# Choosing the PSUM pool for output-projection accumulators interleaved with the attention steps

A Trainium2 kernel in Tile, reviewed for correctness before it was run.

## The reference

~~~python
import math
import jax, jax.numpy as jnp
from jax import lax
import numpy as np
D_MODEL = 1024
BATCH = 1
SEQ = 1024
DEPTH = 1
GRID_W = 64
CTX_LEN = 256
EPS = 1e-6
NA_HEADS = 8
HEAD_DIM = 64
NA_WIDTH = NA_HEADS * HEAD_DIM
NA_ROWS = 8
NA_COLS = 16
ROPE_THETA = 10000.0
SSD_HEADS = 8
SSD_HEAD_DIM = 64
SSD_WIDTH = SSD_HEADS * SSD_HEAD_DIM
SSD_GROUPS = 2
SSD_STATE = 128
SSD_CONV = 3
SSD_CHUNK = 128
GN = SSD_GROUPS * SSD_STATE
XBC_WIDTH = SSD_WIDTH + 2 * GN
MIX_WIDTH = NA_WIDTH + SSD_WIDTH
IN_WIDTH = 3 * NA_WIDTH + SSD_WIDTH + XBC_WIDTH + 2 * SSD_HEADS
D_FF = 2816
FFN_CONV = 3
kernel_name = "hymba_na_ssd_convglu_prefix_dit"
def rms_norm(x, w):
    xf = x.astype(jnp.float32)
    y = xf * lax.rsqrt(jnp.mean(xf * xf, axis=-1, keepdims=True) + EPS)
    return (y * w.astype(jnp.float32)).astype(x.dtype)
def modulate(h, shift, scale):
    return h * (1.0 + scale) + shift
def flip(t):
    return jnp.flip(t, axis=1)
def depthwise_conv(x, w, b):
    k, ch = w.shape
    y = lax.conv_general_dilated(
        x, w[:, None, :].astype(x.dtype), window_strides=(1,),
        padding=[(k // 2, k // 2)], dimension_numbers=("NWC", "WIO", "NWC"),
        feature_group_count=ch)
    return y + b
def axial_rope(x, row_pos, col_pos):
    n_freq = x.shape[-1] // 4
    freqs = ROPE_THETA ** (-jnp.arange(n_freq, dtype=jnp.float32) / n_freq)
    ang = jnp.concatenate([row_pos[:, None] * freqs, col_pos[:, None] * freqs], axis=-1)
    cos = jnp.cos(ang)[None, :, None, :]
    sin = jnp.sin(ang)[None, :, None, :]
    x1, x2 = jnp.split(x.astype(jnp.float32), 2, axis=-1)
    return jnp.concatenate([x1 * cos - x2 * sin, x1 * sin + x2 * cos], axis=-1).astype(x.dtype)
def neighbourhood_attention(q, k, v, k_ctx, v_ctx, rpb, rows):
    bsz, s, nh, dh = q.shape
    kh = min(NA_ROWS, rows)
    scale = dh ** -0.5
    qg = q.reshape(bsz, rows, GRID_W, nh, dh)
    kg = k.reshape(bsz, rows, GRID_W, nh, dh)
    vg = v.reshape(bsz, rows, GRID_W, nh, dh)
    col = np.arange(GRID_W)
    col_start = np.clip(col - NA_COLS // 2, 0, GRID_W - NA_COLS)
    col_idx = col_start[:, None] + np.arange(NA_COLS)
    dc = col_idx - col[:, None] + (NA_COLS - 1)
    n_loc = kh * NA_COLS
    def row_block(r):
        rs = jnp.clip(r - kh // 2, 0, rows - kh)
        k_win = lax.dynamic_slice_in_dim(kg, rs, kh, axis=1)[:, :, col_idx]
        v_win = lax.dynamic_slice_in_dim(vg, rs, kh, axis=1)[:, :, col_idx]
        q_r = lax.dynamic_index_in_dim(qg, r, axis=1, keepdims=False)
        dr = rs + jnp.arange(kh) - r + (NA_ROWS - 1)
        bias = rpb[:, dr[None, :, None], dc[:, None, :]]
        s_loc = jnp.einsum("bwhd,brwkhd->bhwrk", q_r, k_win) * scale + bias
        s_ctx = jnp.einsum("bwhd,bchd->bhwc", q_r, k_ctx) * scale
        scores = jnp.concatenate([s_loc.reshape(bsz, nh, GRID_W, n_loc), s_ctx], axis=-1)
        p = jax.nn.softmax(scores.astype(jnp.float32), axis=-1).astype(v.dtype)
        p_loc = p[..., :n_loc].reshape(bsz, nh, GRID_W, kh, NA_COLS)
        return (jnp.einsum("bhwrk,brwkhd->bwhd", p_loc, v_win)
                + jnp.einsum("bhwc,bchd->bwhd", p[..., n_loc:], v_ctx))
    out = lax.map(row_block, jnp.arange(rows))
    return out.transpose(1, 0, 2, 3, 4).reshape(bsz, s, nh * dh)
def context_attention(q, k, v):
    bsz, lc, nh, dh = q.shape
    s = jnp.einsum("bqhd,bkhd->bhqk", q, k) * dh ** -0.5
    p = jax.nn.softmax(s.astype(jnp.float32), axis=-1).astype(v.dtype)
    return jnp.einsum("bhqk,bkhd->bqhd", p, v).reshape(bsz, lc, nh * dh)
def ssd_prep(p_xbc_dt, conv_w, conv_b, dt_bias):
    bsz, l, _ = p_xbc_dt.shape
    xbc = jax.nn.silu(depthwise_conv(p_xbc_dt[..., :XBC_WIDTH], conv_w, conv_b))
    xs = xbc[..., :SSD_WIDTH].reshape(bsz, l, SSD_HEADS, SSD_HEAD_DIM)
    bm = xbc[..., SSD_WIDTH:SSD_WIDTH + GN].reshape(bsz, l, SSD_GROUPS, SSD_STATE)
    cm = xbc[..., SSD_WIDTH + GN:].reshape(bsz, l, SSD_GROUPS, SSD_STATE)
    dt_raw = p_xbc_dt[..., XBC_WIDTH:].reshape(bsz, l, 2, SSD_HEADS).astype(jnp.float32)
    dt = jax.nn.softplus(dt_raw + dt_bias.astype(jnp.float32))
    return xs, bm, cm, dt
def ssd_chunked(xs, dt, a, bm, cm, h0):
    bsz, l, nh, hp = xs.shape
    g, n = bm.shape[2], bm.shape[3]
    e = nh // g
    q = SSD_CHUNK
    nc = l // q
    xc = xs.reshape(bsz, nc, q, g, e, hp)
    bc = bm.reshape(bsz, nc, q, g, n)
    cc = cm.reshape(bsz, nc, q, g, n)
    dtc = dt.reshape(bsz, nc, q, g, e)
    cum = jnp.cumsum(dtc * a.reshape(g, e), axis=2)
    seg = cum[:, :, :, None] - cum[:, :, None, :]
    lower = np.tril(np.ones((q, q), dtype=bool))[:, :, None, None]
    decay = jnp.exp(jnp.where(lower, seg, -jnp.inf))
    cb = jnp.einsum("bcign,bcjgn->bcijg", cc, bc)
    m = cb[..., None] * decay * dtc[:, :, None]
    y_diag = jnp.einsum("bcijge,bcjgep->bcigep", m, xc)
    w_end = jnp.exp(cum[:, :, -1:] - cum) * dtc
    states = jnp.einsum("bcjgn,bcjge,bcjgep->bcgepn", bc, w_end, xc)
    chunk_decay = jnp.exp(cum[:, :, -1])
    def step(h, inp):
        dec, st = inp
        return h * dec[..., None, None] + st, h
    h_final, h_in = lax.scan(step, h0.reshape(bsz, g, e, hp, n).astype(states.dtype),
                             (jnp.moveaxis(chunk_decay, 1, 0), jnp.moveaxis(states, 1, 0)))
    h_in = jnp.moveaxis(h_in, 0, 1)
    y_off = jnp.einsum("bcign,bcgepn,bcige->bcigep", cc, h_in, jnp.exp(cum))
    return (y_diag + y_off).reshape(bsz, l, nh, hp), h_final.reshape(bsz, nh, hp, n)
def ssd_final_state(xs, dt, a, bm):
    bsz, l, nh, hp = xs.shape
    g, n = bm.shape[2], bm.shape[3]
    e = nh // g
    cum = jnp.cumsum(dt * a, axis=1)
    w = (jnp.exp(cum[:, -1:] - cum) * dt).reshape(bsz, l, g, e)
    h = jnp.einsum("blgn,blge,blgep->bgepn", bm, w, xs.reshape(bsz, l, g, e, hp))
    return h.reshape(bsz, nh, hp, n)
def ssd_bidirectional(z, xs, bm, cm, dt, a, d_skip, norm_w, h0_fwd, h0_bwd):
    y_f, h_f = ssd_chunked(xs, dt[..., 0, :], a[0], bm, cm, h0_fwd)
    y_b, h_b = ssd_chunked(flip(xs), flip(dt[..., 1, :]), a[1], flip(bm), flip(cm), h0_bwd)
    y = y_f + flip(y_b) + d_skip[:, None] * xs
    bsz, l = xs.shape[:2]
    y = y.reshape(bsz, l, SSD_WIDTH) * jax.nn.silu(z)
    return rms_norm(y, norm_w), h_f, h_b
def conv_glu(h, w_up, conv_w, conv_b, w_down):
    gate, val = jnp.split(h @ w_up, 2, axis=-1)
    gate = depthwise_conv(gate, conv_w, conv_b)
    return (jax.nn.silu(gate) * val) @ w_down
def hybrid_layer(x, ctx, c, c_ctx, ada_w, ada_b, norm1_w, w_in, rpb, ssd_conv_w, ssd_conv_b,
                 dt_bias, a_log, ssd_d, ssd_norm_w, w_out, norm2_w, ffn_w_up, ffn_conv_w,
                 ffn_conv_b, ffn_w_down, rows, row_pos, col_pos, update_ctx):
    bsz, s, _ = x.shape
    lc = ctx.shape[1]
    mod = (jax.nn.silu(c) @ ada_w + ada_b)[:, None, :]
    mod_c = (jax.nn.silu(c_ctx) @ ada_w + ada_b)[None, None, :]
    sh1, sc1, g1, sh2, sc2, g2 = jnp.split(mod, 6, axis=-1)
    sh1c, sc1c, g1c, sh2c, sc2c, g2c = jnp.split(mod_c, 6, axis=-1)
    a = -jnp.exp(a_log.astype(jnp.float32))
    h = modulate(rms_norm(x, norm1_w), sh1, sc1)
    hc = modulate(rms_norm(ctx, norm1_w), sh1c, sc1c)
    p = h @ w_in
    col_ssd = 3 * NA_WIDTH + SSD_WIDTH
    if update_ctx:
        pc = hc @ w_in
        qc = pc[..., :NA_WIDTH].reshape(bsz, lc, NA_HEADS, HEAD_DIM)
        kvc = pc[..., NA_WIDTH:3 * NA_WIDTH]
        zc = pc[..., 3 * NA_WIDTH:col_ssd]
        sc_in = pc[..., col_ssd:]
    else:
        kvc = hc @ w_in[:, NA_WIDTH:3 * NA_WIDTH]
        sc_in = hc @ w_in[:, col_ssd:]
    kc = kvc[..., :NA_WIDTH].reshape(bsz, lc, NA_HEADS, HEAD_DIM)
    vc = kvc[..., NA_WIDTH:].reshape(bsz, lc, NA_HEADS, HEAD_DIM)
    q = axial_rope(p[..., :NA_WIDTH].reshape(bsz, s, NA_HEADS, HEAD_DIM), row_pos, col_pos)
    k = axial_rope(p[..., NA_WIDTH:2 * NA_WIDTH].reshape(bsz, s, NA_HEADS, HEAD_DIM), row_pos, col_pos)
    v = p[..., 2 * NA_WIDTH:3 * NA_WIDTH].reshape(bsz, s, NA_HEADS, HEAD_DIM)
    attn = neighbourhood_attention(q, k, v, kc, vc, rpb, rows)
    xs_c, bm_c, cm_c, dt_c = ssd_prep(sc_in, ssd_conv_w, ssd_conv_b, dt_bias)
    if update_ctx:
        zero = jnp.zeros((bsz, SSD_HEADS, SSD_HEAD_DIM, SSD_STATE), jnp.float32)
        y_c, h_fwd, h_bwd = ssd_bidirectional(zc, xs_c, bm_c, cm_c, dt_c, a, ssd_d, ssd_norm_w, zero, zero)
    else:
        h_fwd = ssd_final_state(xs_c, dt_c[..., 0, :], a[0], bm_c)
        h_bwd = ssd_final_state(flip(xs_c), flip(dt_c[..., 1, :]), a[1], flip(bm_c))
    xs, bm, cm, dt = ssd_prep(p[..., col_ssd:], ssd_conv_w, ssd_conv_b, dt_bias)
    y_ssd, _, _ = ssd_bidirectional(p[..., 3 * NA_WIDTH:col_ssd], xs, bm, cm, dt, a, ssd_d,
                                    ssd_norm_w, h_fwd, h_bwd)
    x = x + g1 * (jnp.concatenate([attn, y_ssd], axis=-1) @ w_out)
    x = x + g2 * conv_glu(modulate(rms_norm(x, norm2_w), sh2, sc2), ffn_w_up, ffn_conv_w, ffn_conv_b, ffn_w_down)
    if update_ctx:
        attn_c = context_attention(qc, kc, vc)
        ctx = ctx + g1c * (jnp.concatenate([attn_c, y_c], axis=-1) @ w_out)
        ctx = ctx + g2c * conv_glu(modulate(rms_norm(ctx, norm2_w), sh2c, sc2c), ffn_w_up, ffn_conv_w, ffn_conv_b, ffn_w_down)
    return x, ctx
def setup_inputs(seed: int = 0) -> dict:
    key = jax.random.key(seed)
    ks = jax.random.split(key, 24)
    f32 = jnp.float32
    def nrm(k, shape, s):
        return s * jax.random.normal(k, shape, f32)
    dt0 = jnp.exp(jax.random.uniform(ks[11], (DEPTH, 2, SSD_HEADS), f32, math.log(1e-3), math.log(1e-1)))
    return {
        "x": nrm(ks[0], (BATCH, SEQ, D_MODEL), 1.0),
        "c": nrm(ks[1], (BATCH, D_MODEL), 1.0),
        "ctx": nrm(ks[2], (BATCH, CTX_LEN, D_MODEL), 1.0),
        "c_ctx": nrm(ks[3], (D_MODEL,), 1.0),
        "ada_w": nrm(ks[4], (DEPTH, D_MODEL, 6 * D_MODEL), 0.5 * D_MODEL ** -0.5),
        "ada_b": nrm(ks[5], (DEPTH, 6 * D_MODEL), 0.02),
        "norm1_w": 1.0 + nrm(ks[6], (DEPTH, D_MODEL), 0.1),
        "w_in": nrm(ks[7], (DEPTH, D_MODEL, IN_WIDTH), D_MODEL ** -0.5),
        "rpb": nrm(ks[8], (DEPTH, NA_HEADS, 2 * NA_ROWS - 1, 2 * NA_COLS - 1), 0.5),
        "ssd_conv_w": nrm(ks[9], (DEPTH, SSD_CONV, XBC_WIDTH), SSD_CONV ** -0.5),
        "ssd_conv_b": nrm(ks[10], (DEPTH, XBC_WIDTH), 0.01),
        "dt_bias": dt0 + jnp.log(-jnp.expm1(-dt0)),
        "a_log": jnp.log(jax.random.uniform(ks[12], (DEPTH, 2, SSD_HEADS), f32, 1.0, 16.0)),
        "ssd_d": 1.0 + nrm(ks[13], (DEPTH, SSD_HEADS), 0.1),
        "ssd_norm_w": 1.0 + nrm(ks[14], (DEPTH, SSD_WIDTH), 0.1),
        "w_out": nrm(ks[15], (DEPTH, MIX_WIDTH, D_MODEL), MIX_WIDTH ** -0.5),
        "norm2_w": 1.0 + nrm(ks[16], (DEPTH, D_MODEL), 0.1),
        "ffn_w_up": nrm(ks[17], (DEPTH, D_MODEL, 2 * D_FF), D_MODEL ** -0.5),
        "ffn_conv_w": nrm(ks[18], (DEPTH, FFN_CONV, D_FF), FFN_CONV ** -0.5),
        "ffn_conv_b": nrm(ks[19], (DEPTH, D_FF), 0.01),
        "ffn_w_down": nrm(ks[20], (DEPTH, D_FF, D_MODEL), D_FF ** -0.5),
        "final_norm_w": 1.0 + nrm(ks[21], (D_MODEL,), 0.1),
    }
def reference(x, c, ctx, c_ctx, ada_w, ada_b, norm1_w, w_in, rpb, ssd_conv_w, ssd_conv_b,
              dt_bias, a_log, ssd_d, ssd_norm_w, w_out, norm2_w, ffn_w_up, ffn_conv_w,
              ffn_conv_b, ffn_w_down, final_norm_w):
    s = x.shape[1]
    rows = s // GRID_W
    t = jnp.arange(s)
    row_pos = (t // GRID_W).astype(jnp.float32)
    col_pos = (t % GRID_W).astype(jnp.float32)
    for i in range(DEPTH):
        x, ctx = hybrid_layer(x, ctx, c, c_ctx, ada_w[i], ada_b[i], norm1_w[i], w_in[i], rpb[i],
                              ssd_conv_w[i], ssd_conv_b[i], dt_bias[i], a_log[i], ssd_d[i],
                              ssd_norm_w[i], w_out[i], norm2_w[i], ffn_w_up[i], ffn_conv_w[i],
                              ffn_conv_b[i], ffn_w_down[i], rows, row_pos, col_pos,
                              update_ctx=(i < DEPTH - 1))
    return rms_norm(x, final_norm_w)
_drawn_inputs = setup_inputs
def setup_inputs(seed=0):
    import zlib
    import numpy as np
    out = dict(_drawn_inputs(seed))
    spreads = {}
    factors = {'ctx': 26.056,
     'rpb': 7.129,
     'ssd_conv_b': 8.0,
     'ssd_d': 8.0,
     'ssd_norm_w': 2.75,
     'ffn_conv_b': 32.198,
     'c_ctx': 8.0}
    for name, (base, spread) in spreads.items():
        noise = np.random.default_rng([zlib.crc32(name.encode()), seed]).standard_normal(out[name].shape)
        drawn = base * np.exp(spread * noise) if base else spread * noise
        out[name] = __import__('jax').numpy.asarray(drawn.astype(out[name].dtype))
    for name, factor in factors.items():
        out[name] = (out[name] * factor).astype(out[name].dtype)
    return out
~~~

## The kernel before

This version passed the check below.

Parts that the change does not touch are left out, as marked.

~~~python
from contextlib import ExitStack
from itertools import chain
import numpy as np
import concourse.bass as bass
import concourse.tile as tile
from concourse import mybir
from concourse._compat import with_exitstack
FP = mybir.dt.float32
FR = mybir.dt.float32r
AF = mybir.ActivationFunctionType
OP = mybir.AluOpType
PSUM = bass.MemoryType.PSUM
DRAM = bass.MemoryType.DRAM
P = 128
T = 1024
TC = 256
KT = 8
ZSTEPS = 1, 1
_T2 = ["ws", "wh", "wl", "ws"], ["wh", "wl", "wh", "ws"], ["wl", "ws", "wl", "wh"]
QK_TAGS = [_T2[i] for i in (0, 1, 2, 1, 0, 1, 2, 0)]
NH = 8
NF = 22
EPS = 1e-6
BIG = 1e30
CB0 = (0, 8, 24, 32)
TYPE = (0, 1, 1, 2)
V_N1, V_N2, V_NF, V_AB, V_CW, V_CB, V_FW, V_FB, V_SN = 0, 8, 16, 24, 72, 96, 104, 170, 192
V_W = 196
@with_exitstack
def hymba(ctx: ExitStack, tc: tile.TileContext, A):
    nc = tc.nc
    act, dve, pool, pe, sp = nc.scalar, nc.vector, nc.gpsimd, nc.tensor, nc.sync
    const = ctx.enter_context(tc.tile_pool(name="const", bufs=1))
    dram = ctx.enter_context(tc.tile_pool(name="dram", bufs=1, space=DRAM))
    def f32(ap):
        return ap.bitcast(FP)
    vec = const.tile([P, V_W], FP, name="vec")
    cst = const.tile([P, 6, P], FP, name="cst")
    row = const.tile([P, 40], FP, name="row")
    ones1 = const.tile([P, 1], FP, name="ones1")
    epst = const.tile([P, 1], FP, name="epst")
    mod = const.tile([P, 48], FP, name="mod")
    modc = const.tile([P, 16], FP, name="modc")
    scl = const.tile([P, 3, KT], FP, name="scl")
# ... lines 45 to 47 left out
    q_d = dram.tile([NH, 2, 2, 32, T], FP, name="q_d")
    k_d = dram.tile([NH, 2, 2, 32, T + TC], FP, name="k_d")
    v_d = dram.tile([4, P, 18, P], FP, name="v_d")
    z_d = dram.tile([T, 512], FP, name="z_d")
    a_d = dram.tile([512, T], FP, name="a_d")
    cum_d = dram.tile([P, P], FP, name="cum_d")
    x1_d = dram.tile([P, KT, T], FP, name="x1_d")
    g_d = dram.tile([NF, P, T], FP, name="g_d")
    wpool = ctx.enter_context(tc.tile_pool(name="wpool", bufs=3, reuse_waits="tile"))
    def w_tile(tag, name):
        return wpool.tile([P, 4 * 264], FP if tag == "ws" else FR, tag=tag, name=name)
# ... lines 59 to 75 left out
    def rstd_rows(ps_pool, wk, sums, n, tag, key, dtag, dg=None, rb=None):
        st = wk.tile([P, 8], FP, tag="r_st", name=f"rst_{key}")
        act.activation(st[:, :n], sums, AF.Sqrt, bias=epst, scale=1.0 / 1024)
        dve.reciprocal(st[:, :n], st[:, :n])
        if rb is None:
            rb = ps_pool.tile([P, n * P], FP, tag=tag, name=f"rb_{key}")
        if dg is None:
            dg = wk.tile([P, n, P], FP, tag=dtag, name=f"dg_{key}", bufs=1)
# ... lines 84 to 90 left out
    hx = pa.enter_context(tc.tile_pool(name="hx", reuse_waits="tile", bufs=1))
    pc = ExitStack()
    hxc = pc.enter_context(tc.tile_pool(name="hxc", reuse_waits="tile", bufs=1))
    hh = hx.tile([P, KT, T], FR, name="hh")
    hl = hx.tile([P, KT, T], FR, name="hl")
    ch = hxc.tile([P, KT, TC], FR, name="ch")
    cl = hxc.tile([P, KT, TC], FR, name="cl")
    mmp = pa.enter_context(tc.tile_pool(name="mmp", reuse_waits="tile", bufs=3, space=PSUM))
    m1p = pa.enter_context(tc.tile_pool(name="m1p", reuse_waits="tile", bufs=2, space=PSUM))
    pre = {}
    with ExitStack() as p0:
        adap = p0.enter_context(tc.tile_pool(name="adap", reuse_waits="tile", bufs=4))
        xin = p0.enter_context(tc.tile_pool(name="xin", reuse_waits="tile", bufs=1))
        wk0 = p0.enter_context(tc.tile_pool(name="wk0", reuse_waits="tile", bufs=2))
        cc = wk0.tile([P, KT, 2], FP, name="cc", bufs=1)
        sc = hx.tile([P, KT, 32], FP, name="sc")
        sel = wk0.tile([P, 2], FP, name="sel", bufs=1)
        xt = xin.tile([P, KT, T], FP, name="xt")
# ... lines 109 to 119 left out
        def stats(wk0, src, n, key):
            st = m1p.tile([P, 8], FP, tag="m1", name=f"stat_{key}")
            acc = wk0.tile([P, n * P], FP, tag=f"sqa{n}", name=f"sqa_{key}", bufs=1)
            for kt in range(KT):
                sq = acc if kt == 0 else wk0.tile([P, n * P], FP, tag=f"ny{n}", name=f"sq_{key}{kt}", bufs=n)
# ... lines 125 to 130 left out
        def ada(b):
            w = adap.tile([P, KT, 256], FP, tag="ada", name=f"adaw{b}")
            sp.dma_start(w, A["ada_w"][b])
            pr = m1p.tile([P, 256], FP, tag="m1", name=f"adap{b}")
# ... lines 135 to 138 left out
            sb = wk0.tile([P, 256], FP, tag="adas", name=f"adas{b}")
            act.activation(sb, pr, AF.Copy)
            mp = m1p.tile([P, 2, 2], FP, tag="m1", name=f"mp{b}")
# ... lines 142 to 146 left out
        def norm(src, rb, a, b, oh, ol, kt, n, key):
            y = wk0.tile([P, n], FP, tag=f"ny{n // P}", name=f"ny_{key}{kt}", bufs=n // P)
# ... lines 149 to 151 left out
        rbt = mmp.tile([P, T], FP, tag="mm", name="rbt")
# ... lines 153 to 173 left out
    dtr = hx.tile([P, 10, 16], FP, name="dtr")
    pr = ExitStack()
    yzp = pr.enter_context(tc.tile_pool(name="yzp", reuse_waits="tile", bufs=1, side="right"))
    yz = yzp.tile([P, 8, 512], FP, name="yz")
    ssq = yzp.tile([P, 8], FP, name="ssq")
    modr = hx.tile([P, 32], FP, name="modr")
# ... lines 180 to 189 left out
    def tok_units(wt, n, ncx, key, evac, step):
        for i in range(0, 8 + ncx, 2):
            src = hs if i < 8 else cs
            ps = mmp.tile([P, 2, 512], FP, tag="mm", name=f"tu_{key}{i}")
# ... lines 194 to 201 left out
    def fm_unit(wt, x, n, pp, tag, key):
        ps = pp.tile([P, n], FP, tag=tag, name=f"fu_{key}")
        mm3(ps, 0, KT, KT, lambda a, k: wt[a][:, k], lambda b, k, t0, t1: x[b][:, k, t0:t1])
        return ps
    with ExitStack() as p1:
        rope = p1.enter_context(tc.tile_pool(name="rope", reuse_waits="tile", bufs=1))
        wk = p1.enter_context(tc.tile_pool(name="wk", reuse_waits="tile", bufs=2))
        cossin = rope.tile([P, 2, T], FP, name="cossin")
# ... lines 210 to 227 left out
        ct = rope.tile([P, KT, TC], FP, name="ct")
# ... lines 229 to 237 left out
        for blk in range(4):
# ... lines 239 to 243 left out
            if not isq:
                oc = wk.tile([P, 2, 2, TC], FR, tag="oc", name=f"oc{blk}", bufs=1)
# ... lines 246 to 251 left out
            o = wk.tile([P, 2, 2, T], FR, tag="qko", name=f"qko{blk}", bufs=1)
            turned = []
            for comp, (c1, c2) in enumerate(((0, 1), (1, 0))):
                t1 = wk.tile([P, T], FP, tag="rp1", name=f"rp1_{blk}{comp}", bufs=2)
                t2 = wk.tile([P, T], FP, tag="rp2", name=f"rp2_{blk}{comp}", bufs=2)
# ... lines 257 to 268 left out
        for b in range(2):
            wt = [load_w(A["wv"][b, hf], 4, 264, f"v{b}{hf}") for hf in range(2)]
            vt = wk.tile([P, 10, 256], FP, tag="vt", name=f"vt{b}", bufs=1)
# ... lines 272 to 289 left out
    ssd = sd.enter_context(tc.tile_pool(name="ssd", reuse_waits="tile", bufs=1, side="right"))
    dtp = sd.enter_context(tc.tile_pool(name="dtp", reuse_waits="tile", bufs=1, side="right"))
    dtv = dtp.tile([P, 10, 16], FP, name="dtv")
    dta = dtp.tile([P, 10, 16], FP, name="dta")
    dtt = ExitStack()
    dtk = dtt.enter_context(tc.tile_pool(name="dtk", reuse_waits="tile", bufs=1))
    dt3 = [dtk.tile([P, 10, 16], FP, name=f"dt3{i}") for i in range(4)]
    na = dtp.tile([P, 16], FP, name="na")
# ... lines 298 to 315 left out
    cp = m1p.tile([P, 3, 2, 8, 8], FP, tag="m1", name="cp")
# ... lines 317 to 319 left out
    cum = dtp.tile([P, 2, 8, 8], FP, name="cum")
    ecum = dtp.tile([P, 2, 8, 8], FP, name="ecum")
    wend = dtp.tile([P, 2, 8, 8], FP, name="wend")
    dec = dtp.tile([P, 2, 8, 8], FP, name="dec")
# ... lines 324 to 329 left out
    cpc = m1p.tile([P, 2, 2, 8], FP, tag="m1", name="cpc")
# ... lines 331 to 337 left out
    wendc = dtp.tile([P, 2, 2, 8], FP, name="wendc")
    act.activation(wendc, cpc, AF.Exp)
    dve.tensor_tensor(wendc, wendc, dtv[:, 8:10].rearrange("p t (d h) -> p t d h", d=2), OP.mult)
    ctp = m1p.tile([P, P], FP, tag="m1", name="ctp")
    pe.transpose(ctp, cum.rearrange("p d c h -> p (d c h)"), ident)
    cts = dtp.tile([P, P], FP, name="cts")
    dve.tensor_copy(cts, ctp)
    sp.dma_start(cum_d, cts)
    bfm = ssd.tile([P, 2, T], FP, name="bfm")
    cfm = ssd.tile([P, 2, T], FP, name="cfm")
    xtm = ssd.tile([P, 8, 512], FP, name="xtm")
    btm = ssd.tile([P, 8, 256], FP, name="btm")
    ctm = ssd.tile([P, 1536], FP, name="ctm")
# ... lines 351 to 354 left out
    def weighted(x, w, key):
        xw = sw.tile([P, 512], FP, tag="xw", name=f"xw{key}")
# ... lines 357 to 362 left out
    def init_state(d, dst):
        ps = pp["one"][0].tile([P, 512], FP, tag=pp["one"][1], name=f"ini{d}")
# ... lines 365 to 367 left out
    def advance(d, c, src, dst):
        xw = weighted(xtm[:, c], wend[:, d, c], f"s{d}{c}")
        tmp = sw.tile([P, 512], FP, tag="adv", name=f"adv{d}{c}")
        pool.tensor_tensor(v8(tmp), v8(src), bc64(dec[:, d, c]), OP.mult)
        yield
        ps = pp["one"][0].tile([P, 512], FP, tag=pp["one"][1], name=f"st{d}{c}")
# ... lines 374 to 377 left out
    def seg_load(c):
        segs[c] = []
        for d in range(2):
            sg = swx[c % 2].tile([P, 8, P], FP, tag=f"seg{d}", name=f"seg{d}_{c}")
# ... lines 382 to 387 left out
    def square(c):
        yb = sw.tile([P, 512], FP, tag="yb", name=f"sq{c}")
# ... lines 390 to 402 left out
    def ssd_chunk(c):
        sl = slice(c * P, (c + 1) * P)
        cb = pp["one"][0].tile([P, 2, P], FP, tag=pp["one"][1], name=f"cb{c}")
        for g in range(2):
            pe.matmul(cb[:, g], bfm[:, g, sl], cfm[:, g, sl], start=True, stop=True)
        cbm = sw.tile([P, 2, 2, P], FP, tag="cbm", name=f"cbm{c}")
# ... lines 409 to 419 left out
        mt = [sw.tile([P, 8, P], FP, tag="mt0", name=f"mt_{c}"),
              swx[1].tile([P, 8, P], FP, tag="mt1", name=f"mt1_{c}") if c else seg[1]]
# ... lines 422 to 434 left out
        yo = pp["big"][0].tile([P, 2, 512], FP, tag=pp["big"][1], name=f"yo{c}")
# ... lines 436 to 439 left out
        xd = sw.tile([P, 512], FP, tag="xd", name=f"xd{c}")
# ... lines 441 to 443 left out
        yd = pp["one"][0].tile([P, 512], FP, tag=pp["one"][1], name=f"yd{c}")
# ... lines 445 to 449 left out
        ya = sw.tile([P, 512], FP, tag="ya", name=f"ya{c}")
        yb = sw.tile([P, 512], FP, tag="yb", name=f"yb{c}")
# ... lines 452 to 462 left out
    wk = p2.enter_context(tc.tile_pool(name="wk2", reuse_waits="tile", bufs=2))
# ... lines 464 to 469 left out
    def to_tm(src, n, dst, key):
        tp = (mmp if n > 4 else m1p).tile([P, n, P], FP, tag="mm" if n > 4 else "m1", name=f"tp_{key}")
# ... lines 472 to 474 left out
    open_sw = lambda: sd.enter_context(tc.tile_pool(name="sw", reuse_waits="tile", bufs=1, side="right"))
    gen = ssd_steps()
    pp = {"one": (m1p, "m1"), "big": (mmp, "mm")}
    todo = []
    for f in range(8):
# ... lines 480 to 485 left out
        if f == 6:
# ... lines 487 to 490 left out
            hf = [sw.tile([P, 512], FP, name=f"hf{i}") for i in range(2)]
        if f < 4:
            o = wk.tile([P, T], FP, tag="xfm", name=f"xfm{f}")
# ... lines 494 to 502 left out
        if f < 6:
            todo.append((o, 8, dst, f"x{f}"))
            o = wk.tile([P, TC], FP, tag="xfc", name=f"xfc{f}")
# ... lines 506 to 510 left out
                next(gen)
    qks = {}
    tabt = [ctm]
    table = lambda m: tabt[1 + m % 2 if m else 0]
    def load_tab(m, j):
        if m < 24:
            c = 640 * j
            sp.dma_start(table(m)[:, c:c + 384], A["tab"][2 * (m // 6) + j, m % 6])
    def load_qk(g):
        hp, rb = g // 2, g % 2
        tags = iter(QK_TAGS[g])
        qk = []
        for h in (2 * hp, 2 * hp + 1):
            tiles = []
            for n in "qk":
                tag = next(tags)
                t = w_tile(tag, f"{n}{g}_{h}")[:, 0:1024]
                tiles.append((f32(t), t) if tag != "ws" else (t, t.bitcast(FR)))
            (qf, qr), (kf, kr) = tiles
            for u in range(2):
                sp.dma_start(qf[64 * u:64 * u + 64].rearrange("p (a t) -> p a t", a=2),
                             q_d[h, :, :, :, 512 * rb:512 * rb + 512].rearrange("a b d t -> (b d) a t"))
            kd = k_d[h].rearrange("a b d t -> (a b d) t")
            sp.dma_start(kf[:, 0:768], kd[:, 256 * rb:256 * rb + 768])
            sp.dma_start(kf[:, 768:1024], kd[:, T:T + TC])
            qk.append((qr.rearrange("p (a t) -> p a t", a=2), kr))
        qks[g] = qk
    with ExitStack() as p4:
        wk = p4.enter_context(tc.tile_pool(name="wk5", reuse_waits="tile", bufs=2))
        for b in range(2):
            wt = [load_w(A["wz"][b, hf_], 4, 256, f"z{b}{hf_}") for hf_ in range(2)]
            def evac_z(i, ps):
                zt = wk.tile([P, 2, 256], FP, tag="zs", name=f"zs{b}{i.start}")
                act.activation(zt, ps[:, :, :256], AF.Silu)
                sp.dma_start(z_d.rearrange("(t p) f -> p t f", p=P)[:, i, 256 * b:256 * b + 256], zt)
            def step():
                if b and not qks:
                    pool.memset(ctm[:, 384:640], 0.0)
                    for j in range(2):
                        load_tab(0, j)
                    load_qk(0)
                for _ in range(ZSTEPS[b]):
                    next(gen)
            tok_units(wt, 256, 0, f"z{b}", evac_z, step)
    pa.close()
    pb = ExitStack()
    at = pb.enter_context(tc.tile_pool(name="at", reuse_waits="tile", bufs=2))
    sx = ExitStack()
    swx.append(sx.enter_context(tc.tile_pool(name="swx", reuse_waits="tile", bufs=1)))
    bigp = pb.enter_context(tc.tile_pool(name="bigp", reuse_waits="tile", bufs=3, space=PSUM))
    onep = pb.enter_context(tc.tile_pool(name="onep", reuse_waits="tile", bufs=1, space=PSUM))
    pp = {"one": (onep, "s1"), "big": (bigp, "big")}
    vps = {}
    def load_v(hp):
        vps[hp] = at.tile([P, 18, P], FP, tag="vp", name=f"vp{hp}", bufs=2)
        sp.dma_start(vps[hp], v_d[hp])
    tabt += [at.tile([P, 1024], FP, name=f"tabt{i}", bufs=1) for i in range(2)]
    for t in tabt[1:]:
        pool.memset(t[:, 384:640], 0.0)
    load_v(0)
    selh = at.tile([8, 4, P], FP, name="selh", bufs=1)
    sp.dma_start(selh, A["selh"])
    steps = [(hp, rb, cb, j) for hp in range(4) for rb in range(2) for cb in range(4) for j in range(2)]
    grid = lambda ap: ap.rearrange("p (r c) -> p r c", c=64)
    live = {}
    def attn_score(n):
        hp, rb, cb, j = steps[n]
        qh, k2 = qks[n // 8][j]
        m = 3 * (n // 8) + TYPE[cb]
        if cb != 2:
            load_tab(m + 1, j)
        lo, ctx0, loc0 = ((128, 512, 128), (256, 256, 512))[j]
        ps = bigp.tile([P, 1024], FP, tag="big", name=f"s{n}")
        kl = grid(k2[:, 0:768])[:, :, CB0[cb]:CB0[cb] + 32]
        for a in range(2):
            qs = qh[:, a, P * cb:P * cb + P]
            pe.matmul(ps[:, loc0:loc0 + 384], qs, kl, start=a == 0, stop=a == 1)
            pe.matmul(ps[:, ctx0:ctx0 + 256], qs, k2[:, 768:1024], start=a == 0, stop=a == 1)
        if n % 8 == 2 and n < 56:
            load_qk(n // 8 + 1)
        if n % 16 == 8 and hp < 3:
            load_v(hp + 1)
        pr = at.tile([P, 640], FP, tag="pr", name=f"pr{n}", bufs=5)
        if n % 8 == 0:
            live["sum"] = at.tile([P, 8], FP, tag="sm", name=f"sm{n}", bufs=2)
        sm = live["sum"]
        mx = at.tile([P, 1], FP, tag="mx", name=f"mx{n}", bufs=4)
        mxi = dve.tensor_tensor_reduce(pr, ps[:, lo:lo + 640], table(m)[:, 384 * j:384 * j + 640], -1.0, BIG, OP.add, OP.min, mx).ins
        act.activation(pr, pr, AF.Exp, bias=mx, scale=-1.0, accum_out=sm[:, n % 8:n % 8 + 1])
        live[n] = (pr, sm)
        if n % 8 == 0:
            attn_sums(n)
        if n % 8 == 7:
            live["sm"] = sm
        live["max"] = mxi
    def attn_turn(n):
        pr, sm = live[n]
        pt = bigp.tile([P, 1024], FP, tag="big", name=f"pt{n}")
        for i in range(5):
            pe.transpose(pt[:, i * P:(i + 1) * P], pr[:, i * P:(i + 1) * P], ident)
        pts = at.tile([P, 640], FP, tag="pts", name=f"pts{n}", bufs=2)
        live["turn"] = act.activation(pts, pt[:, 0:640], AF.Copy).ins
        live[n] = pts
    def attn_sums(n):
        sm = live.pop("sm", None)
        if sm is None:
            return
        dve.reciprocal(sm, sm)
        sp_ = onep.tile([8, P], FP, tag="s1", name=f"smt{n}")
        pe.transpose(sp_, sm, ident)
        st = at.tile([8, P], FP, tag="st", name=f"st{n}", bufs=1)
        dve.tensor_copy(st, sp_)
        live["sums", (n - 1) // 8] = st
    av_t = {}
    def attn_out(n):
        hp, rb, cb, _ = steps[n]
        vp = vps[hp]
        if n % 8 == 0:
            av_t[0] = onep.tile([P, 4, P], FP, tag="av", name=f"av{n}")
        av = av_t[0]
        pp = [live.pop(n), live.pop(n + 1)]
        for i in range(5):
            for j in range(2):
                key = i - 2 * j
                vt = vp[:, 4 * cb + rb + key if 0 <= key < 3 else 16 + (i - 3 if key > 2 else i), 64 * j:64 * j + 64]
                pe.matmul(av[64 * j:64 * j + 64, cb], vt, pp[j][:, i * P:(i + 1) * P],
                          start=i == 0, stop=i == 4, skip_group_check=True)
        if n % 8 == 6:
            ao = at.tile([P, 8, 4, 16], FP, tag="ao", name=f"ao{n}", bufs=1)
            g4 = lambda ap: ap.rearrange("p b (r c) -> p b r c", r=8)
            av4 = ao.rearrange("p r b c -> p b r c")
            act.activation(av4, g4(av), AF.Copy)
            st = live.pop(("sums", n // 8))
            rp = onep.tile([P, 4, P], FP, tag="s1", name=f"rp{n}")
            for cb in range(4):
                pe.matmul(rp[:, cb], selh[:, cb], st,
                          start=True, stop=True)
            dve.tensor_tensor(av4, g4(rp), av4, OP.mult)
            ao = ao.rearrange("p r b c -> p (r b c)")
            if (0, rb) in out:
                split_attn(rb, hp, ao)
            else:
                sp.dma_start(a_d[hp * P:(hp + 1) * P, 512 * rb:512 * rb + 512], ao)
                out["stored"].append((rb, hp))
    out = {"stored": []}
    def split_attn(hf_, k, src):
        h, l = (o[:, k] for o in out[0, hf_])
        act.activation(h, src, AF.Copy)
        dve.tensor_tensor(l, src, f32(h), OP.subtract)
    ssum = [yz[:, 2]]
    def out_unit(ps, parts, f2, hf_, f):
        c = slice(512 * hf_, 512 * hf_ + 512)
        for i, (k0, wt) in enumerate(parts):
            mm3(ps, 4 * i, 4 * i + 4, 4 * len(parts), lambda a, k: wt[a][:, k % 4, f2 * P:f2 * P + P],
                lambda b, k, t0, t1: out[k0, hf_][b][:, k % 4])
        dve.scalar_tensor_tensor(xa[:, f, c], ps, mod[:, 16 + f:17 + f], xa[:, f, c], OP.mult, OP.add)
    def out_steps():
        nonlocal xa
        sx.close()
        sd.close()
        opp = pr.enter_context(tc.tile_pool(name="opp", reuse_waits="tile", bufs=1, side="right"))
        accp = pr.enter_context(tc.tile_pool(name="accp", reuse_waits="tile", bufs=1, side="right"))
        xa = accp.tile([P, KT, T], FP, name="xa")
        for k0 in (0, 4):
            for hf_ in range(2):
                out[k0, hf_] = [opp.tile([P, 4, 512], FR, name=f"op{k0}{hf_}{a}") for a in range(2)]
        st = at.tile([P, 8], FP, name="yst", bufs=1)
        act.activation(st, ssq, AF.Sqrt, bias=epst, scale=1.0 / 512)
        dve.reciprocal(st, st)
        for c in range(8):
            yn = at.tile([P, 512], FP, tag="yn", name=f"yn{c}")
            dve.tensor_scalar(yn, yz[:, c], st[:, c:c + 1], None, OP.mult)
            tp = onep.tile([P, 4, P], FP, tag="s1", name=f"ytp{c}")
            for f in range(4):
                pe.transpose(tp[:, f], yn[:, f * P:(f + 1) * P], ident)
            yt = yn.rearrange("p (f t) -> p f t", f=4)
            dve.tensor_tensor(yt, tp, vec[:, V_SN:V_SN + 4][:, :, None].to_broadcast([P, 4, P]), OP.mult)
            h, l = (o[:, :, P * (c % 4):P * (c % 4) + P] for o in out[4, c // 4])
            act.activation(h, yt, AF.Copy)
            pool.tensor_tensor(l, yt, f32(h), OP.subtract)
            sp.dma_start(xa[:, c], A["xt"][:, c])
            yield
        for fp in range(4):
            wt = load_w(A["w_out"][fp, 1], 4, 256, f"wos{fp}")
            for f2 in range(2):
                f = 2 * fp + f2
                out_unit(out_bank(f"os{f}"), ((4, wt),), f2, 0, f)
                yield
        while out["n"] < 60:
            yield
        attn_in(0)
        yield
        for fp in range(4):
            wt = load_w(A["w_out"][fp, 0], 4, 256, f"woa{fp}")
            for f2 in range(2):
                f = 2 * fp + f2
                out_unit(out_bank(f"oa{f}"), ((0, wt),), f2, 0, f)
                x1_stats(0, f)
                yield
    def out_bank(name):
        pt, tag = (bigp, "big") if out["n"] >= 64 else (onep, "s1")
        return pt.tile([P, 512], FP, tag=tag, name=name)
    def attn_in(hf_):
        for k in [k for h, k in out["stored"] if h == hf_]:
            ain = yz[:, 6 + k % 2]
            sp.dma_start(ain, a_d[k * P:(k + 1) * P, 512 * hf_:512 * hf_ + 512])
            split_attn(hf_, k, ain)
    def x1_stats(hf_, f):
        c = slice(512 * hf_, 512 * hf_ + 512)
        sp.dma_start(x1_d[:, f, c], xa[:, f, c])
        acc = ssum[hf_]
        sq = yz[:, 4 + f % 2] if f else acc
        act.activation(sq, xa[:, f, c], AF.Square)
        if f:
            dve.tensor_tensor(acc, acc, sq, OP.add)
    xa = None
    work = chain(gen, out_steps())
    for n in range(len(steps) + 3):
        out["n"] = n
        if n < 64:
            attn_score(n)
        elif n == 64:
            attn_sums(n)
        if 0 <= n - 2 < 64:
            attn_turn(n - 2)
        if 0 <= n - 3 < 64 and (n - 3) % 2 == 0:
            attn_out(n - 3)
        with ExitStack() as hold:
            if 1 < n < 44:
                for k in ("max", "turn"):
                    hold.enter_context(tc.issue_after(live[k]))
            next(work, None)
    for _ in work:
        pass
    pb.close()
    psp = ctx.enter_context(tc.tile_pool(name="psp", reuse_waits="tile", bufs=8, space=PSUM))
    def bank(name, n=512):
        return psp.tile([P, n], FP, tag="b", name=name)
    def rms_rows(parts, wk, key, dg=None):
        ss = bank(f"ss{key}", 4)
        for i, a in enumerate(parts):
            for t in range(4):
                pe.matmul(ss[:, t:t + 1], a[:, t * P:(t + 1) * P], ones1, start=i == t == 0, stop=i + 1 == len(parts),
                          skip_group_check=True)
        return lambda: rstd_rows(psp, wk, ss, 4, "b", key, "r_dg", dg)
    opq = pr.enter_context(tc.tile_pool(name="opq", reuse_waits="tile", bufs=1, side="right"))
    opx = [opq.tile([P, 4, 512], FR, name=f"opx{i}") for i in range(4)]
    op6 = ctx.enter_context(tc.tile_pool(name="op6", reuse_waits="tile", bufs=1))
    opz = [op6.tile([P, 4, 512], FR, name=f"opz{a}") for a in range(2)]
    ssum.append(op6.tile([P, 512], FP, name="ssum1"))
    bst = [op6.tile([P, 4, 256], FP, name="bst"), yz[:, 6:8].rearrange("p a (b t) -> p (a b) t", b=2)]
    bops = [opx[0:2], opx[2:4], opz, out[4, 0], out[0, 0], out[4, 1], out[0, 1]]
    gslots = [[x[:, i] for x in bops[o]] for o in range(7) for i in range(4)][:NF - 8]
    sops = [[x[:, i:i + 2].rearrange("p a (b t) -> p (a b) t", b=2) for x in bops[o]]
            for o, i in ((4, 0), (4, 2), (5, 0), (5, 2), (6, 0), (6, 2), (3, 2))]
    yzf = yz.rearrange("p a b -> p (a b)")
    ORDER = ((0, 4), (1, 1), (2, 2), (3, 0), (4, 3), (5, 0), (6, 3))
    B_SUMS = (((0, 0),), ((1, 0), (0, 0), OP.subtract), ((1, 1),), ((0, 0), (1, 1), OP.add),
              ((0, 1), (1, 1), OP.subtract), ((1, 0), (1, 1), OP.add), ((0, 0), (0, 1), OP.add))
    def b_ops(hf_, which):
        y = lambda i, j: xa[:, 4 * i:4 * i + 4, 512 * hf_ + 256 * j:512 * hf_ + 256 * j + 256]
        for o in which:
            e = B_SUMS[o]
            src = y(*e[0])
            if len(e) > 1:
                t = bst[o % 2]
                dve.tensor_tensor(t, src, y(*e[1]), e[2])
                src = t
            h, l = (x[:, :, 256 * hf_:256 * hf_ + 256] for x in bops[o])
            act.activation(h, src, AF.Copy)
            dve.tensor_tensor(l, src, f32(h), OP.subtract)
    units = [(p, v) for p in range(NF // 2) for v in range(2)]
    passes = [0, 1, 0] + list(range(2, len(units)))
    stg, aops = {}, {}
    def a_load(n, src=None, stage=None):
        if src is None:
            p, v = units[passes[n]]
            src = [A["w_up"][v * NF + 2 * p + i] for i in range(2)]
        (d11, d12), (d21, d22) = ((x[:, 0:512], x[:, 512:1024]) for x in src)
        x1, x2 = stage or (w_tile("ws", f"as{n}{i}") for i in range(2))
        x3 = w_tile("ws", f"as{n}2")
        s0, s1, s2, s3, s4 = (x[:, 512 * i:512 * i + 512] for x, i in ((x1, 0), (x1, 1), (x2, 0), (x2, 1), (x3, 0)))
        sp.dma_start(x1[:, 0:1024], src[1])
        for t in (s2, s3, s4):
            sp.dma_start(t, d11)
        for t, d in ((s0, d22), (s2, d12), (s3, d22)):
            pool.dma_start(t, d, accum_op=OP.add)
        stg[n] = [s0, s1, s2, s3, s4, (s1, d12), (s4, d21)]
    def a_less(n, o):
        s, d = stg[n][o]
        t = yzf[:, 512 * (o - 5):512 * (o - 4)]
        act.activation(t, s, AF.Copy, scale=-1.0)
        pool.dma_start(t, d, accum_op=OP.add)
        stg[n][o] = t
    def a_ops(n, which):
        for o in which:
            if o % 2 == 0:
                out["ab"] = [w_tile(t, f"{t}u{n}{o}")[:, 0:1024].rearrange("p (o k f) -> p o k f", o=2, k=4)
                             for t in ("wh", "wl")]
            if o in (1, 4):
                a_less(n, 5 if o == 1 else 6)
            h, l = (x[:, o % 2] for x in out["ab"])
            src = stg[n][o].rearrange("p (k f) -> p k f", k=4)
            act.activation(h, src, AF.Copy)
            dve.tensor_tensor(l, src, f32(h), OP.subtract)
            aops[n, o] = (h, l)
    def product(n, o, ps, t0, t1):
        for k in range(4):
            for p, (a, b) in enumerate(((0, 0), (0, 1), (1, 0))):
                first, end = k == 0 and p == 0, k == 3 and p == 2
                mm = pe.matmul(ps[:, t0:t1], aops[n, o][a][:, k], bops[o][b][:, k, t0:t1],
                               start=first and o < 5 and (t0 == 0 or n == 2), stop=end, skip_group_check=True)
        if o == 5:
            out["late"] = mm.ins
    def combine(o, bk, r, t0, t1):
        tb = lambda i: yzf[:, 1024 + 512 * i + t0:1024 + 512 * i + t1]
        m1, m4, m5, m45 = (tb(i) for i in range(4))
        pv = lambda ap: ap.rearrange("p (h t) -> p h t", t=256)
        half = lambda ap, b: ap.rearrange("p (h b t) -> p b h t", h=2, b=2)[:, b, t0 // 256:t1 // 256]
        a_, b_, c_, d_, e_ = (x[:, t0:t1] for x in bk)
        if o == 1:
            act.activation(m4, b_, AF.Copy)
            dve.tensor_tensor(half(r[1], 0), pv(e_), pv(m4), OP.add)
        elif o == 2:
            out["copy"] = act.activation(m5, c_, AF.Copy).ins
            dve.tensor_tensor(m45, m4, m5, OP.subtract)
        elif o == 3:
            out["copy"] = act.activation(m1, a_, AF.Copy).ins
            out["less"] = dve.tensor_tensor(m1, m1, e_, OP.subtract).ins
        elif o == 4:
            dve.tensor_tensor(half(r[0], 1), pv(d_), pv(m5), OP.add)
        elif o == 5:
            dve.tensor_tensor(half(r[0], 0), pv(a_), pv(m45), OP.add)
        elif o == 6:
            dve.tensor_tensor(half(r[1], 1), pv(d_), pv(m1), OP.add)
    def finish(u, r):
        p, v = units[u]
        for i in range(2):
            f = 2 * p + i
            tmp = xa[:, 6 + i]
            if v:
                dve.tensor_tensor(r[i], r[i], tmp, OP.mult)
                pool.dma_start(g_d[f], r[i])
            else:
                cw = vec[:, V_FW + 3 * f:V_FW + 3 * f + 3]
                act.activation(tmp, r[i], AF.Identity, bias=vec[:, V_FB + f:V_FB + f + 1], scale=cw[:, 1:2])
                dve.scalar_tensor_tensor(tmp[:, 1:], r[i][:, :T - 1], cw[:, 0:1], tmp[:, 1:], OP.mult, OP.add)
                dve.scalar_tensor_tensor(tmp[:, :T - 1], r[i][:, 1:], cw[:, 2:3], tmp[:, :T - 1], OP.mult, OP.add)
                act.activation(tmp, tmp, AF.Silu)
    wk = ctx.enter_context(tc.tile_pool(name="wk6", reuse_waits="tile", bufs=2))
    dve.scalar_tensor_tensor(scl[:, 2], mod[:, 32:40], 1.0, vec[:, V_N2:V_N2 + 8], OP.add, OP.mult)
    def norm2(hf_, which):
        c = slice(512 * hf_, 512 * hf_ + 512)
        rb = rms_rows((ssum[hf_],), wk, f"f{hf_}", bst[0][:, 0:2].rearrange("p a (b t) -> p (a b) t", b=2))
        yield
        rb = rb()
        for kt in range(KT):
            dve.scalar_tensor_tensor(xa[:, kt, c], xa[:, kt, c], scl[:, 2, kt:kt + 1], rb, OP.mult, OP.mult)
            act.activation(xa[:, kt, c], xa[:, kt, c], AF.Identity, bias=mod[:, 24 + kt:25 + kt])
            if kt % 2:
                yield
        for o in which:
            b_ops(hf_, (o,))
            yield
    attn_in(1)
    first = norm2(0, range(5))
    for f in range(KT):
        if f % 2 == 0:
            parts = [(4 - 4 * j, load_w(A["w_out"][f // 2, 1 - j], 4, 256, f"wo{j}{f}")) for j in range(2)]
        out_unit(bank(f"oc{f}"), parts, f % 2, 1, f)
        x1_stats(1, f)
        for _ in range(2 if 0 < f < 6 else 1):
            next(first, None)
    a_load(0)
    a_ops(0, range(6))
    for _ in first:
        pass
    b_ops(0, (5, 6))
    second = norm2(1, range(7))
    def g_fetch(hf_, ks):
        for k in ks:
            sp.dma_start(f32(gslots[k - 8][1]), g_d[k, :, 512 * hf_:512 * hf_ + 512])
    def g_split(ks):
        for k in ks:
            h, l = gslots[k - 8]
            act.activation(h, f32(l), AF.Copy)
            dve.tensor_tensor(l, f32(l), f32(h), OP.subtract)
    def dn_load(p, hf_, j, i):
        k0 = 8 + 7 * j
        return load_w(A["w_down"][2 * p + i, :, k0 * P:(k0 + 7) * P], 7, P, f"dn{p}{hf_}{j}{i}")
    first_dn = []
    whole = [(o, 0, 512) for o in range(7)]
    parts = [[(o, 256 * h, 256 * h + 256) for o in range(7)] for h in range(2)]
    for n, u in enumerate(passes):
        last = n + 1 == len(passes)
        bk = [bank(f"u{n}_{i}") for i in range(5)]
        r = [xa[:, (4 if units[u][1] else 0) + i] for i in range(2)]
        for o, t0, t1 in (parts[0], parts[0][:6] + parts[1][:6] + whole[6:], parts[1])[n] if n < 3 else whole:
            j = ORDER[o][1]
            if n == 1 and t0 == 256:
                for _ in second:
# ... lines 912 to 1070 left out
_OUT = (1, T, 1024)
# ... lines 1072 to 1076 left out
def _consts():
# ... lines 1078 to 1086 left out
    cs = np.stack([np.tile(np.cos(ang), (4, 1)), np.tile(np.sin(ang), (4, 1))], 1)
# ... lines 1088 to 1132 left out
def kernel(**inputs):
# ... lines 1134 to 1138 left out
    for k, v in arrays.items():
        feeds[f"in_{k}"] = v
        A[k] = nc.dram_tensor(f"in_{k}", v.shape, mybir.dt.from_np(v.dtype), kind="ExternalInput").ap()
    A["out"] = nc.dram_tensor("out", (P, 8, T), FP, kind="ExternalOutput").ap()
# ... lines 1143 to 1148 left out
~~~

## The change

The output projection runs as filler work between attention steps, and its accumulators come from the single-slot `s1` tag until a chosen step, then from the three-slot `big` tag. The change moves that switch from step 64 to step 50. Projection units late in the attention loop can then rotate over three double-bank slots instead of queueing behind `ytp`, `smt` and `rp` on one bank. The arithmetic and the order of emission stay the same.

~~~diff
--- before.py
+++ after.py
@@ -707,9 +707,9 @@
                 out_unit(out_bank(f"oa{f}"), ((0, wt),), f2, 0, f)
                 x1_stats(0, f)
                 yield
     def out_bank(name):
-        pt, tag = (bigp, "big") if out["n"] >= 64 else (onep, "s1")
+        pt, tag = (bigp, "big") if out["n"] >= 50 else (onep, "s1")
         return pt.tile([P, 512], FP, tag=tag, name=name)
     def attn_in(hf_):
         for k in [k for h, k in out["stored"] if h == hf_]:
             ain = yz[:, 6 + k % 2]
~~~

## The check

The check is the build for the chip, then a run in the instruction-level simulator with its race detector on. The run must end, and the outputs must be finite and agree with the reference within bounds. The ways it can end:

A. it passes
B. a data race: two accesses to the same memory (SBUF, PSUM or DRAM) that nothing orders, a PSUM bank conflict among them
C. a semaphore race: a wait that different increments can meet, or an increment or clear that is not ordered with a wait and can change what the wait sees
D. deadlock or hang: instructions wait on each other for ever, whether the build finds the cycle, the simulator stops, or the run times out
E. NaN or inf turns up in an output or on the way
F. wrong values: finite, but they differ from the reference by more than the check allows
G. a read of memory that was never written or still holds another tile's data, or an access out of bounds
H. the build refuses the kernel: no space, an operand or instruction that the hardware rules do not allow, or a check of the builder such as low-precision accumulation
I. the chip stops the program with an error

## The review, before the run

**PSUM capacity and shapes.** `bigp` has three slots of `[P, 1024]` fp32, which is six banks. `onep` has `s1` and `av`, one bank each. The total of eight is unchanged. A `[P, 512]` tile fits one bank of a `big` slot, and `out_unit` opens and closes its own accumulation group. Safe.

**Races and numerics.** Tile orders the matmuls, the `scalar_tensor_tensor` that drains the bank, and the next owner of the slot. No operand, dtype or index changes. Safe.

**Slot order in `big`.** This place deserves the least trust. Tiles of one tag are first written in code order. At each step the loop writes `s{n}`, then `pt{n-2}`, then whatever `next(work, None)` emits. A projection tile on `big` at step n must therefore be written before `s{n+1}`. On `s1` it stood in no score's way.

**What the projection's first write needs.** The matmul needs `wt = load_w(A["w_out"][fp, 1], ...)`. `load_w` is hidden, but the tags and the two-part result imply one `ws` staging tile plus one `wh` and one `wl` tile. `wpool` has `bufs=3` per tag, and `load_qk` draws on the same tags.

- Group 6 uses `_T2[2]`: `wl, ws, wl, wh`.
- Group 7 uses `_T2[0]`: `ws, wh, wl, ws`.
- Together they hold 3 `ws`, 2 `wh` and 3 `wl`, so `ws` and `wl` are full.
- Group 7 is loaded at n = 50 (`n % 8 == 2 and n < 56`), ahead of that step's filler work.
- Group 6's only `ws` tile is the K tile of its j = 0 head. Scores 48, 50, 52 and 54 read it, so it is free only after score 54. The first `wl` tile to free is that head's Q tile, also after score 54.

A `load_w` emitted at n = 50 to 53 therefore cannot get its slots until `s54` has been multiplied.

**When the loads come.** `out_steps` yields eight times for the `yn` chunks, then once per `os` unit, with a load every second unit. The hold `if 1 < n < 44` suggests that the SSD generator ends near step 44. The `yn` chunks then take 44–51 and `wos0` lands at 52. The units take 52–59, which agrees with `while out["n"] < 60`.

The closed chain at n = 52 is:
1. `os0` (`big`) waits for `wos0`.
2. `wos0` waits for group 6's `ws` slot, which waits for `s54`.
3. `s54` (`big`) must follow `s53`, which must follow `os0`.

Nothing breaks this, and three `big` slots do not help because the order of first writes is the obstacle. Any first unit between steps 44 and 53 puts a load inside 50–53 and meets the same cycle.

**Why the old threshold was safe.** On `s1`, the attention tiles around this window are `rp` at step 49, `smt56` at 56 and `rp` at 57. Scores 53–55 never wait for an `os` tile, group 6 drains, and `wos0` loads late. From 54 onward the load follows `s54` in code and is safe on either tag.

**Other waits checked.** `ytp` tiles stay on `s1` and depend on `yz` and `yst`, not on scores. `oa` units begin after step 60, when group 6 is finished, so the threshold is harmless for them. `pr` (5), `pts` (2) and `mx` (4) are unaffected.

**Remaining doubt.** The SSD step count is hidden. If `os` units started at 54 or later, or their last load came before 50, the cycle would not close. A switch at 50 makes most sense if units run after it.

Chances: A 18%, B 2%, C 1%, D 74%, E 1%, F 2%, G 1%, H 1%, I 0%.

Forecast: D

## The result

The version deadlocked.

~~~text
DeadlockException: Deadlock detected!
Tile ws_wos0_5108 (needed by I-5111, InstDMACopy from kernel.py::63) is waiting for a slot of tag 'ws' of pool 'wpool' (bufs=3); all of that tag's slots are held by k6_6_4698, k7_7_5023, q7_6_5016.
If the tiles on a line above must be live at the same time, raise bufs= for their tag or give some of them another tag.
  line 1143, in kernel: with tile.TileContext(nc, schedule_with_timeline_sim=True) as tc:
~~~

## The repair

A later version passed the same check. Against the failing version:

~~~diff
--- before.py
+++ after.py
@@ -702,19 +702,19 @@
         yield
         for fp in range(4):
             wt = load_w(A["w_out"][fp, 0], 4, 256, f"woa{fp}")
             for f2 in range(2):
                 f = 2 * fp + f2
                 out_unit(out_bank(f"oa{f}"), ((0, wt),), f2, 0, f)
                 x1_stats(0, f)
                 yield
     def out_bank(name):
-        pt, tag = (bigp, "big") if out["n"] >= 50 else (onep, "s1")
+        pt, tag = (bigp, "big") if out["n"] >= 56 else (onep, "s1")
         return pt.tile([P, 512], FP, tag=tag, name=name)
     def attn_in(hf_):
         for k in [k for h, k in out["stored"] if h == hf_]:
             ain = yz[:, 6 + k % 2]
             sp.dma_start(ain, a_d[k * P:(k + 1) * P, 512 * hf_:512 * hf_ + 512])
             split_attn(hf_, k, ain)
     def x1_stats(hf_, f):
         c = slice(512 * hf_, 512 * hf_ + 512)
         sp.dma_start(x1_d[:, f, c], xa[:, f, c])
~~~

## Why

**The message.** `ws_wos0` is the staging tile of `load_w(A["w_out"][fp, 1], 4, 256, f"wos{fp}")` at `fp = 0`. It waits for one of the three `ws` slots, which are held by `k6_6`, `q7_6` and `k7_7`.

The tag table gives exactly these holders:
- Group 6 uses `_T2[2]`, `"wl", "ws", "wl", "wh"`. Only the K tile of head 6 is `ws`.
- Group 7 uses `_T2[0]`, `"ws", "wh", "wl", "ws"`. Q of head 6 and K of head 7 are `ws`.

**Code order.** `if n % 8 == 2 and n < 56: load_qk(n // 8 + 1)` loads group 6 at step 42 and group 7 at step 50. First writes of one tag follow code order, so `wos0` stands after group 7's load. It is therefore emitted no earlier than the filler work of step 50.

`k6_6` serves `j = 0` of steps 48 to 55, which means scores 48, 50, 52 and 54. It is the first of the three holders to become free, after `s54`. The group 7 tiles are needed until scores 62 and 63.

**The cycle.** A wait on a later reader is harmless while that reader can run ahead. The changed line, `(bigp, "big") if out["n"] >= 50`, took that away. The first unit `os0` is emitted in the same `next(work, None)` as `wos0`, and it now takes a tile of the tag `big`, as every score does. For a step from 50 to 53 the code order on `big` is `os0`, then `s54`.

1. `os0`'s first write is a matmul on the weights staged through `ws_wos0`.
2. `ws_wos0` waits for `k6_6`, whose last reader is `s54`.
3. `s54` may not be first written before `os0`.

The three `big` slots do not help. The order of first writes blocks `s54`, not a lack of space.

**Before the change.** At the threshold 64, `os0` sat on `s1`. The attention's own `s1` tiles nearest this window are `rp` at step 49 and `smt56` at step 56. So `s54` needed nothing from `os0`, ran, freed `k6_6` and let `wos0` load.

**The repair.** The one changed constant, `out["n"] >= 56`, removes the fault. Units emitted at steps 50 to 55 go back to `s1`, so no projection tile stands before `s54` on `big`. Units from step 56 on stand after `s54` and `s55`, the last readers of group 6, so the slots that group 6 held come free from work that is earlier in the code. The wait of `wos0` on `k6_6` is still there. The cycle through it is gone, so this cures the fault rather than silencing the check.

By the same count a threshold of 54 would also break this cycle, since `s54` is written before that step's filler work. Not run.

**Not settled.** The exact step of `wos0` is open. The holders put it at 50 or later, and the closed cycle puts it at 53 or earlier. The message names only the `ws` half. The `big` half rests on the code, and on the runs at 64 and 56 passing while 50 fails with nothing else changed. The body of `load_w` is not printed.

## On a chip

The fault does no harm on a chip in this form, because the builder stops while it schedules and no program comes out. This rests on the tool message, raised at `with tile.TileContext(nc, schedule_with_timeline_sim=True) as tc:`. The same waits written by hand would be the unsatisfiable set of dependencies that the Trainium skill's page "Debugging Trainium Hangs" lists as a cause of hangs.

## The review in hindsight

The review was right, and its chain matches the message: it had `wos0` waiting for group 6's `ws` slot with all three slots taken by groups 6 and 7. Two steps decided it. One was reading the new tag as a place in line: "A projection tile on `big` at step n must therefore be written before `s{n+1}`". The other was counting `_T2` for groups 6 and 7 to find "3 `ws`, 2 `wh` and 3 `wl`", with `s54` as the reader that frees the first `ws` slot.

It also checked why the old threshold worked by listing the `s1` tiles around the window, and its remark that step 54 onward is safe agrees with the repair at 56.

The step "`wos0` lands at 52" was a guess from `if 1 < n < 44`, and the message and the code together fix only a step from 50 to 53. The review marked that doubt itself and covered the starting steps from 44 to 53, so the forecast did not hang on step 52 itself, though it did hang on the hidden step count falling in that range.

## What to carry to other kernels

When a tile moves to another tag, list the tiles of that tag that come later in the code, because their first writes now wait for its first write. Then follow what that first write needs, through operands and staging slots, and look for a holder whose last reader is one of those later tiles. More slots on the new tag do not open such a cycle. Where a step threshold picks the tag, check whether it falls, in code order, after the last reader that the waiting load depends on.
